# A change to a kernel

A Trainium2 kernel in raw Bass. Each change is traced through the code before it is run; then its result is given, and at the end why.

## The inputs

From the reference program:

~~~python
D_MODEL = 1024
BATCH = 1
SEQ = 1024
DEPTH = 2
GRID_W = 64
CTX_LEN = 256
D_MIX = 1024
HEAD_DIM = 64
EPS = 1e-6
A_GROUPS = 4
A_WIDTH = A_GROUPS * HEAD_DIM
CHUNK = 128
B_HEADS = 8
B_KV_HEADS = 2
B_GROUP = B_HEADS // B_KV_HEADS
B_WIDTH = B_HEADS * HEAD_DIM
B_KV_WIDTH = B_KV_HEADS * HEAD_DIM
Q_BLOCK = 128
ATTN_SCALE = HEAD_DIM ** -0.5
ROPE_THETA = 10000.0
HALF_ROT = HEAD_DIM // 2
ROPE_FREQS = HALF_ROT // 2
C_HEADS = 4
C_WIDTH = C_HEADS * HEAD_DIM
M_CHUNK = 128
F_BIAS_LO = 3.0
F_BIAS_HI = 6.0
SPLIT_SIZES = (A_WIDTH, A_WIDTH, A_WIDTH,
               B_WIDTH, B_KV_WIDTH, B_KV_WIDTH, B_WIDTH,
               C_WIDTH, C_WIDTH, C_WIDTH, C_WIDTH, C_WIDTH, 4 * C_HEADS)
D_IN = 3 * A_WIDTH + 2 * B_WIDTH + 2 * B_KV_WIDTH + 5 * C_WIDTH + 4 * C_HEADS
DEPTH_2 = 1
GLA_HEADS = 4
GLA_DK = 128
GLA_DV = 256
GLA_RANK = 16
GLA_TAU = 16.0
GLA_CHUNK = 64
GLA_QK = GLA_HEADS * GLA_DK
GLA_V = GLA_HEADS * GLA_DV
RET_HEADS = 4
RET_DK = 128
RET_DV = 256
def setup_inputs(seed=0):
    out = dict(first_inputs(seed))
    for name, value in second_inputs(seed + 1).items():
        if name != "x":
            out[name + "_2"] = value
    return out
def setup_inputs(seed=0):
    import zlib
    import numpy as np
    out = dict(_drawn_inputs(seed))
    spreads = {}
    factors = {'b_s': 8.0,
     'g_q': 8.0,
     'g_k': 8.0,
     'g_head': 5.52,
     'b_router_group_2': 3.547,
     'b_router_expert_2': 3.763}
    for name, (base, spread) in spreads.items():
        noise = np.random.default_rng([zlib.crc32(name.encode()), seed]).standard_normal(out[name].shape)
        drawn = base * np.exp(spread * noise) if base else spread * noise
        out[name] = __import__('jax').numpy.asarray(drawn.astype(out[name].dtype))
    for name, factor in factors.items():
        out[name] = (out[name] * factor).astype(out[name].dtype)
    return out
~~~

## The kernel

This version passes the check below. Parts that the changes do not touch are left out, as marked.

~~~python
from contextlib import ExitStack
import numpy as np
import concourse.bass as bass
from concourse import mybir
F32 = mybir.dt.float32
I32 = mybir.dt.int32
U32 = mybir.dt.uint32
ALU = mybir.AluOpType
ACT = mybir.ActivationFunctionType
AX = mybir.AxisListType.X
NC_T = 2
NL_T = 8
NT = NC_T + NL_T
T = NT * 128
# ... lines 15 to 26 left out
    def by(self, *key):
        self.n += self.step
        assert self.at.setdefault(key, self.n) == self.n, key
        return self.sem, self.step
    def of(self, *key):
        return self.sem, (self.at[key] if self.counted else self.at.get(key, 1))
# ... lines 33 to 39 left out
    def seq(self, e, ins):
        self.n += 1
        ins.then_inc(self.sem, 1)
        e.wait_ge(self.sem, self.n)
# ... lines 44 to 57 left out
def mm(e, out, pairs):
    n = len(pairs)
    for i, (l, r) in enumerate(pairs):
        ins = e.matmul(out, l, r, start=(i == 0), stop=(i == n - 1))
    return ins
def turn(e, pairs, idn):
    for o, i in pairs:
        ins = e.transpose(o, i, idn)
    return ins
def tile(t):
    return slice(t * 128, (t + 1) * 128)
# ... lines 69 to 72 left out
        self.arena, self.at = arena, 0
# ... lines 74 to 83 left out
def lockstep(units):
    units = list(units)
    while units:
        units = [u for u in units if next(u, units) is not units]
def staggered(units):
    before = None
    for u in units:
        for x in (u, before, u, before):
            if x is not None:
                next(x, None)
        before = u
    next(before, None)
    next(before, None)
def program(nc, I, out):
    with ExitStack() as ctx:
        arena = ctx.enter_context(nc.sbuf_tensor("arena", [128, ARENA], F32))
        psum = ctx.enter_context(nc.psum_tensor("psum", [128, 8, 512], F32))
# ... lines 101 to 106 stand in the diff
            s = Signal(ctx.enter_context(nc.semaphore(name)), step)
            every.append(s)
# ... lines 109 to 113 left out
        def landed(name):
            return signal(name, 16)
        P = [psum[:, i, :] for i in range(8)]
# ... lines 117 to 122 left out
        vo, ao, go = own("vector_step"), own("scalar_step"), own("gpsimd_step")
# ... lines 124 to 129 left out
        def all_met(e, stage):
            for n in met:
                e.wait_ge(*met[n].of(stage))
        al = Arena(arena)
        ident, ones, sel4, bsel, small = al(128), al(128), al(4, 128), al(128), al(64)
# ... lines 135 to 163 left out
        proj, turned, prod = signal("pe_projected"), signal("pe_turned"), signal("pe_multiplied")
        acop, aexp, arst = signal("a_copied"), signal("a_exponentials"), signal("a_rstd")
        vsta, vcop, vmul = signal("v_statistics"), signal("v_copied"), signal("v_products")
        gmul = signal("g_products")
        const_in, stage_in = landed("constants_landed"), landed("stage_constants_landed")
        rows_in = [landed(f"rows_landed{t}") for t in range(NT)]
        stored = [landed(f"rows_stored{i}") for i in range(2)]
        rope_in = [landed(f"rope_landed{i}") for i in range(2)]
        hn_out = [landed(f"hn_stored{i}") for i in range(NL_T)]
        xg_in = [landed(f"tokens_landed{i}") for i in range(3)]
        dn_in = [landed(f"down_landed{i}") for i in range(4)]
        yb_out = [landed(f"block_stored{i}") for i in range(3)]
# ... lines 176 to 181 stand in the diff
                             (gns[:, 2, :], I["norm_mix"]), (nf, I["norm_ffn"]), (badd[0], I["b_ada"][0]),
# ... lines 183 to 190 left out
        def v_setup(e):
            e.memset(ones, 1.0).then_inc(*vmul.by("ones"))
            e.memset(bsel, 0.0)
            e.memset(sel4, 0.0).then_inc(*vmul.by("sel"))
# ... lines 195 to 201 left out
        def a_setup(e):
            e.wait_ge(*const_ready())
            for i in range(2):
                if i:
                    e.wait_ge(*vmul.of("silu", 0))
                e.activation(ctmp, cvec[:, i], ACT.Exp, scale=-1.0).then_inc(*aexp.by("silu", i))
        def ada_src(n, g):
            return I["w_ada"][n][g] if n < 2 else I["w_ada2"][g]
        def g_pad(e, n, pad):
            go.seq(e, e.memset(pad, 0.0))
            e.wait_ge(*vmul.of("silu", 0 if n < 2 else 1))
            e.tensor_copy(pad[:, :, 0:2], cvec[:, 0 if n < 2 else 1]).then_inc(*gmul.by("pad", n))
        def pe_ada(e, n, g, pad, bank):
            w = weight(("ada", n, g), 512)
            e.wait_ge(*w_ready(("ada", n, g)))
            e.wait_ge(*gmul.of("pad", n))
# ... lines 218 to 222 left out
        def v_ada_row(e, n, g, mrow, bank):
# ... lines 224 to 226 left out
            e.tensor_copy(mrow, bank.rearrange("p (j c) -> p j c", j=4)).then_inc(*vcop.by("ada", n, g))
        def pe_ada_turn(e, n, g, mrow, bank):
            e.wait_ge(*vcop.of("ada", n, g))
# ... lines 230 to 237 left out
        al.at = top
        xnT, Y = al(8, T), al(NT, 1024)
        AM, gates_b = al(8, 2), al(16)
# ... lines 241 to 257 left out
        def pe_ada0(e):
            e.wait_ge(*const_ready())
            e.wait_ge(*vmul.of("ones"))
# ... lines 261 to 267 left out
        def v_am(e, l):
            X, xT, scale, M, ss, sq = norm_parts(l)
# ... lines 270 to 276 left out
        def a_norm(e, l):
            X, xT, scale, bias, ss, sq = norm_parts(l)
# ... lines 279 to 289 left out
            for t in range(NT):
                v = 1 if t < NC_T else 0
                e.wait_ge(*turned.of("norm", l, t, 0))
                for j in range(4):
                    ins = e.activation(xT[:, j, tile(t)], P[2 * (t % 4)][:, tile(j)], ACT.Identity,
                                       bias=bias[:, j, v:v + 1], scale=scale[:, j, v:v + 1])
                ins.then_inc(*acop.by("norm", l, t))
        def v_norm(e, l):
            X, xT, scale, bias, ss, sq = norm_parts(l)
            e.wait_ge(*arst.of("ss", l))
            e.tensor_scalar(ss, ss, 1.0 / 1024, 1e-6, ALU.mult, ALU.add).then_inc(*vsta.by("norm", l))
# ... lines 301 to 313 left out
        def g_norm(e, l):
            X, xT, scale, bias, ss, sq = norm_parts(l)
# ... lines 316 to 319 left out
        def pe_norm(e, l):
            X, xT, scale, bias, ss, sq = norm_parts(l)
# ... lines 322 to 328 left out
        al.at = keep
# ... lines 330 to 334 left out
        def gm_pair(l, p):
            return [t for t in (2 * p, 2 * p + 1) if t in tiles_of(l)]
# ... lines 337 to 372 left out
        def a_gm(e, l):
            for p in range(NT // 2 + 1):
                if p:
# ... lines 376 to 391 left out
                    for t in ts:
                        e.wait_ge(*vsta.of("gmzlog", l, t))
                        e.activation(t4a[:, t % 2, :], t4a[:, t % 2, :], ACT.Exp).then_inc(*aexp.by("gmzs", l, t))
                if p < NT // 2:
                    for t in (2 * p, 2 * p + 1):
                        e.wait_ge(*proj.of("gm1", l, t))
                        e.activation(KV[:, t, :], P[t % 2][:, 256:512], ACT.Copy).then_inc(*acop.by("kv", l, t))
                        if t in tiles_of(l):
# ... lines 400 to 405 left out
                            e.activation(vu[:, t % 4, :], P[2 + t % 2], ACT.Copy).then_inc(*acop.by("gmx", l, t))
# ... lines 407 to 465 left out
        def v_gm(e, l):
            for p in range(NT // 2):
                lockstep([v_gm_tile(e, l, t) for t in gm_pair(l, p)])
        al.at = keep
# ... lines 470 to 476 stand in the diff
            all_met(e, ("gm", l))
            e.dma_start(rope, I["k_rope1"]).then_inc(*stage_in.by("rope", l))
            e.dma_start(gqk[:, 0, :], I["g_q"][l].partition_broadcast(128)).then_inc(*stage_in.by("g_q", l))
            e.dma_start(gqk[:, 1, :], I["g_k"][l].partition_broadcast(128)).then_inc(*stage_in.by("qk", l))
            load_w(e, ("in", l, 5), I["w_in"][5][l], 512, proj.of("gm1", l, NT - 1))
        def qk_parts(t, kind):
            n = 2 if kind == "k" else 8
            x_ = KV[:, t, 0:128] if kind == "k" else qs[:, t % 4, :]
            y_, z_, st = t1b[:, t % 2, 0:64 * n], t2b[:, t % 2, 0:64 * n], stb[:, t % 2, 0:n]
            return n, x_, y_, z_, st
        def qk_kinds(l, t):
            return ("k", "q") if t in tiles_of(l) else ("k",)
        def pe_qk(e, l):
            w = weight(("in", l, 2), 512)
            e.wait_ge(*w_ready(("in", l, 2)))
            def tail(t):
                yield
# ... lines 494 to 500 stand in the diff
                    e.wait_ge(*vmul.of("qk", l, t, "q"))
                    if t - 2 in tiles_of(l):
                        e.wait_ge(*acop.of("qT", l, t - 2))
                    turn(e, [(P[4 + t % 2][:, tile(j)], qs[:, t % 4, tile(j)]) for j in range(4)], ident
# ... lines 505 to 516 left out
        def a_qk(e, l):
            def norm(t, kind):
                n, x_, y_, z_, st = qk_parts(t, kind)
                e.wait_ge(*vsta.of("qk", l, t, kind))
                ao.seq(e, e.activation(st, st, ACT.Ln))
                e.activation(st, st, ACT.Exp, scale=-0.5).then_inc(*arst.by("qk", l, t, kind))
            for p in range(NT // 2 + 1):
                ts, before = (2 * p, 2 * p + 1), (2 * p - 2, 2 * p - 1)
                if p < NT // 2:
                    for t in ts:
                        if t in tiles_of(l):
# ... lines 528 to 530 left out
                            e.activation(qs[:, t % 4, :], P[t % 2], ACT.Copy).then_inc(*acop.by("q", l, t))
                if p:
                    for t in before:
                        e.wait_ge(*turned.of("k", l, t))
                        e.activation(kT[:, :, tile(t)], P[2 + t % 2][:, 0:256].rearrange("p (g t) -> p g t", g=2),
                                     ACT.Copy).then_inc(*acop.by("kT", l, t))
                    for t in before:
                        if t in tiles_of(l):
                            e.wait_ge(*turned.of("q", l, t))
# ... lines 540 to 558 stand in the diff
                    x5 = x_.rearrange("p (h r s f) -> p h r s f", h=n, r=2, s=2)
                    z5 = z_.rearrange("p (h r s f) -> p h r s f", h=n, r=2, s=2)
                    s5 = rope[:, t - NC_T, 64:128].rearrange("p (r s f) -> p r s f", r=2, s=2)
                    e.wait_ge(*vsta.of("qkn", l, t, kind))
                    e.wait_ge(*stage_in.of("qk", l))
                    for r in range(2):
                        for s in range(2):
# ... lines 566 to 574 stand in the diff
                n, x_, y_, z_, st = qk_parts(t, kind)
                x3 = x_.rearrange("p (h d) -> p h d", h=n)
                y3 = y_.rearrange("p (h d) -> p h d", h=n)
                e.wait_ge(*gmul.of("sq", l, t, kind))
                m = vo.did(e.tensor_reduce(st, y3, AX, ALU.add))
                yield
                e.wait_ge(*m)
                e.tensor_scalar(st, st, 1.0 / 64, 1e-6, ALU.mult, ALU.add).then_inc(*vsta.by("qk", l, t, kind))
                yield
                e.wait_ge(*arst.of("qk", l, t, kind))
                m = vo.did(e.tensor_tensor(x3, x3, bc(st, 64), ALU.mult))
                yield
                e.wait_ge(*m)
                ins = e.tensor_tensor(x3, x3, mid(gqk[:, 0 if kind == "q" else 1, :], n), ALU.mult)
                if t >= NC_T:
                    ins.then_inc(*vsta.by("qkn", l, t, kind))
                    yield
                    e.wait_ge(*vsta.of("qkn", l, t, kind))
                    m = vo.did(e.tensor_tensor(y3, x3, mid(rope[:, t - NC_T, 0:64], n), ALU.mult))
                    yield
                    e.wait_ge(*m)
                    e.wait_ge(*gmul.of("rot", l, t, kind))
                    ins = e.tensor_tensor(x_, y_, z_, ALU.add)
                ins.then_inc(*vmul.by("qk", l, t, kind))
# ... lines 599 to 615 stand in the diff
            e.wait_ge(*w_ready(("in", l, 5)))
            for t in gm_pair(l, p):
                for n, w in ((0, w3), (1, w5)):
                    if t - 1 in tiles_of(l):
                        e.wait_ge(*vmul.of("gate", l, t - 1, n))
                    mm(e, P[6 + n], [(xnT[:, k, tile(t)], w[:, k, :]) for k in range(8)]
                       ).then_inc(*proj.by("gate", l, t, n))
        def a_gate(e, l, p):
            for t in gm_pair(l, p):
                t1, t2 = t1g[:, t % 2, :], t2g[:, t % 2, :]
                for n, x, x1 in ((0, t1, t1), (1, t2, t2[:, 0:256])):
                    e.wait_ge(*proj.of("gate", l, t, n))
                    if t - 2 in tiles_of(l):
                        e.wait_ge(*vmul.of("gate", l, t - 2, n))
# ... lines 630 to 635 stand in the diff
                e.wait_ge(*aexp.of("gate", l, t, 0))
                v_logsig(e, t1, P[6], t1).then_inc(*vsta.by("gatelog", l, t, 0))
                e.wait_ge(*aexp.of("gates", l, t, 0))
                e.tensor_tensor(Y[:, t, 256:768], P[6], t1, ALU.mult).then_inc(*vmul.by("gate", l, t, 0))
                e.wait_ge(*aexp.of("gate", l, t, 1))
                vo.seq(e, v_logsig(e, t2, P[7], t2))
                e.tensor_tensor(t2[:, 0:256], t2[:, 0:256], t2[:, 256:512], ALU.add).then_inc(*vsta.by("gatelog", l, t, 1))
# ... lines 643 to 648 stand in the diff
        mrow1 = KV[:, 0:4, 0:128]
# ... lines 650 to 678 left out
        def pe_att(e, l):
            units = att_units(l)
# ... lines 681 to 684 left out
            def turn_P(u, g):
                take(g % 2)
                n = att_tiles(l, u) * 128
                turn(e, [(P[5 + g % 2][:, tile(2 * j + r)], Pm[:, u % 2, r * n + (2 * g + j) * 128:r * n + (2 * g + j + 1) * 128])
                         for j in range(2) for r in range(2)], ident).then_inc(*turned.by("P", l, u, g))
                bank_free[g % 2] = copied_P(l, u, g)
            def turn_values(u):
                e.wait_ge(*acop.of("values", l, u))
                take(1)
                turn(e, [(P[6][:, 0:128], Of[:, u % 2, :])], ident).then_inc(*turned.by("values", l, u))
                bank_free[1] = vmul.of("att", l, u)
            for u in range(len(units) + 2):
                if u < len(units):
# ... lines 698 to 701 left out
                    for r, a_, b_ in score_parts(l, u):
                        if (r, a_, n) == (1, 0, T):
                            e.wait_ge(*prod.of("scores", l, u, 0, T))
                        ins = e.matmul(att_scores(l, u, r)[:, a_:b_], qT[64 * r:64 * r + 64, h // 2, tile(t)],
                                       kT[64 * r:64 * r + 64, h // 4, a_:b_], start=True, stop=True)
                        if (r, b_) in ((0, T), (0, n - 256), (1, 256)) or n < T:
                            ins.then_inc(*prod.by("scores", l, u, r, b_))
# ... lines 709 to 741 left out
        def v_att(e, l):
            units = att_units(l)
            for u in range(len(units) + 2):
# ... lines 745 to 759 left out
                if 0 < u <= len(units):
                    for g in range(3, att_tiles(l, u - 1) // 2):
                        e.wait_ge(*turned.of("P", l, u - 1, g))
                        e.tensor_copy(PT[:, half(g)], P[5 + g % 2]).then_inc(*vcop.by("PT", l, u - 1, g))
# ... lines 764 to 778 left out
        def a_att(e, l):
            units = att_units(l)
            for u in range(len(units) + 1):
                if u:
                    for g in range(min(3, att_tiles(l, u - 1) // 2)):
                        e.wait_ge(*turned.of("P", l, u - 1, g))
                        e.activation(PT[:, half(g)], P[5 + g % 2], ACT.Copy).then_inc(*acop.by("PT", l, u - 1, g))
                if u < len(units):
                    n, st = att_tiles(l, u) * 128, sts[:, u % 4, :]
                    if u > 1:
                        e.wait_ge(*turned.of("P", l, u - 2, att_tiles(l, u - 2) // 2 - 1))
                    for r in range(2):
                        e.wait_ge(*vsta.of("att", l, u, r))
                        e.activation(Pm[:, u % 2, r * n:(r + 1) * n], att_scores(l, u, r), ACT.Exp, bias=st[:, 2 + r:3 + r],
                                     scale=0.125, accum_out=st[:, 4 + r:5 + r]).then_inc(*aexp.by("att", l, u, r))
                if u:
# ... lines 795 to 798 left out
                    e.activation(Of[:, v % 2, :], P[7][:, 0:128], ACT.Copy).then_inc(*acop.by("values", l, v))
        al.at = keep
        kc, va, qkT = al(NT, 256), al(NT, 4, 65), al(4, T)
        graw, gcol, LILF = al(2, 256), al(2, 2, 64), al(2, T)
# ... lines 803 to 819 stand in the diff
            e.wait_ge(*w_ready(("in", l, 4)))
            e.wait_ge(*w_ready(("in", l, 6)))
# ... lines 822 to 870 stand in the diff
            return l < DEPTH - 1 or c >= NC_T
        def rows4(d):
            return slice(32 * d, 32 * d + 4)
# ... lines 874 to 907 stand in the diff
                to, frm, m3 = by_chunk(stack[r, :]), by_chunk(NM[r, :]), by_chunk(M[r, :])
# ... lines 909 to 916 left out
                ins = e.tensor_tensor(by_chunk(stack[64 + 32 * d:68 + 32 * d, :]), by_chunk(Wd[r, :]),
# ... lines 918 to 923 stand in the diff
                ins = e.tensor_tensor(dx[r], bc(ends, 4), mid(ident[r, 32 * d:32 * d + 4], NT), ALU.mult)
            ins.then_inc(*vsta.by("ends", l))
# ... lines 926 to 935 stand in the diff
                e.activation(colA[:, c0:c0 + n], P[c0 // 4][:, 0:n * 128].rearrange("p (c g x) -> p c g x", c=n, g=4)[:, :, :, 0:4],
                             ACT.Exp)
# ... lines 938 to 940 left out
            for d in range(2):
                e.activation(colM[:, :, d, :], m3[:, :, 32 * d:32 * d + 4], ACT.Exp, scale=-1.0)
# ... lines 943 to 947 left out
        def pe_gates(e, l):
            e.wait_ge(*vsta.of("nm", l))
# ... lines 950 to 953 left out
            e.wait_ge(*vsta.of("stack", l))
# ... lines 955 to 966 left out
        def g_gates(e, l):
            e.memset(stack, 0.0).then_inc(*gmul.by("stack", l))
# ... lines 969 to 971 left out
        def g_keys(e, l, d, n):
            c = scan_order(d)[n]
            if n < NT - 1:
                e.tensor_tensor(kw[:, d, n % 2, :].rearrange("p (h n) -> p h n", h=4),
                                kc[:, c, :].rearrange("p (h n) -> p h n", h=4), bc(colA[:, c, 2 + d, :], 64), ALU.mult
                                ).then_inc(*gmul.by("kw", l, d, n))
        def second(d, n):
            m = scan_order(1 - d).index(scan_order(d)[n])
            return m if m < n else None
        def step_of(l, d, n):
            c = scan_order(d)[n]
# ... lines 983 to 996 stand in the diff
                for j in range(2):
                    for r in range(2):
                        p = 64 * r
                        e.matmul(pr[r][:, tile(j)], qkT[p:p + 64, 2 + j, cs], qkT[p:p + 64, j, cs], start=True, stop=True)
# ... lines 1001 to 1021 left out
            if n < NT - 1:
                kw3 = kw[:, d, n % 2, :].rearrange("p (h n) -> p h n", h=4)
                e.wait_ge(*gmul.of("kw", l, d, n))
                for h in range(4):
                    p, j = 64 * (h % 2), h // 2
                    ins = e.matmul(pO[p:p + 64, 260 + j * 65:325 + j * 65], kw3[:, h, :], va[:, c, h, :], start=True, stop=True)
            ins.then_inc(*prod.by("out", l, d, n))
            yield
# ... lines 1030 to 1047 stand in the diff
                    ins = e.tensor_tensor(n4[:, :, r, :], pr[r][:, 256:386].rearrange("p (j n) -> p j n", j=2), bc(g2, 65), ALU.mult)
                ins.then_inc(*vmul.by("inter", l, d, n))
            yield
            if full:
                e.wait_ge(*aexp.of("arg", l, d, n))
                for r in range(2):
                    D4 = Dm[:, d, :].rearrange("p (j r t) -> p j r t", j=2, r=2)[:, :, r, :]
# ... lines 1055 to 1066 left out
            if full:
                e.wait_ge(*vmul.of("inter", l, d, n))
                e.tensor_tensor(nd[:, d, :], pO[:, 0:260], nd[:, d, :], ALU.add).then_inc(*vmul.by("num", l, d, n))
# ... lines 1070 to 1082 left out
            if full and second(d, n) is not None:
                e.wait_ge(*gmul.of("sq", l, d, n))
                vo.seq(e, e.tensor_reduce(s_[:, 4:8], sqb[:, d, :].rearrange("p (h n) -> p h n", h=4), AX, ALU.add))
                e.tensor_scalar(s_[:, 4:8], s_[:, 4:8], 1.0 / 64, 1e-6, ALU.mult, ALU.add).then_inc(*vsta.by("hn", l, d, n))
        def a_step(e, l, d, n):
            c, cs, full, full1 = step_of(l, d, n)
            if full:
                e.wait_ge(*vsta.of("arg", l, d, n))
                for h in range(4):
                    ins = e.activation(Dm[:, d, tile(h)], Dm[:, d, tile(h)], ACT.Exp, bias=colW[:, c, d, h:h + 1])
                ins.then_inc(*aexp.by("arg", l, d, n))
# ... lines 1094 to 1097 left out
            if full and second(d, n) is not None:
# ... lines 1099 to 1101 left out
                e.activation(s_, s_, ACT.Exp, scale=-0.5).then_inc(*arst.by("hn", l, d, n))
        def g_step(e, l, d, n):
            c, cs, full, full1 = step_of(l, d, n)
# ... lines 1105 to 1111 left out
            if full and second(d, n) is not None:
# ... lines 1113 to 1115 left out
                e.tensor_tensor(sqb[:, d, :], HF[:, c, :], HF[:, c, :], ALU.mult).then_inc(*gmul.by("sq", l, d, n))
            yield
            if full and second(d, n) is not None:
# ... lines 1119 to 1121 left out
                e.wait_ge(*stage_in.of("g_head", l))
                go.seq(e, e.tensor_tensor(HF[:, c, :], HF[:, c, :], gh, ALU.mult))
                e.tensor_tensor(Y[:, c, 768:1024], HF[:, c, :], Y[:, c, 768:1024], ALU.mult).then_inc(*gmul.by("y", l, d, n))
# ... lines 1125 to 1132 left out
        al.at = top
        yT = al(8, T)
        al.at = keep
# ... lines 1136 to 1249 left out
        al.at = top
# ... lines 1251 to 1254 left out
        al.at = work
# ... lines 1256 to 1268 left out
        al.at = work
# ... lines 1270 to 1335 left out
        def a_gla_in(e, h):
            e.wait_ge(*stage_in.of("wlr", h))
            for d, b_ in ((0, bf), (1, bb)):
                for n, (a0, a1) in enumerate(COLS3):
                    e.wait_ge(*proj.of("z", h, d, n))
                    e.activation(b_[:, a0:a1], P[3 * d + n][:, 0:a1 - a0], ACT.Identity,
                                 bias=bz[:, 4 * d + h:4 * d + h + 1]).then_inc(*acop.by("z", h, d, n))
# ... lines 1343 to 1375 left out
        def gla_sums(d):
            b_ = bb if d else bf
# ... lines 1378 to 1524 left out
        def pe_gla_out(e, h, c):
            hf, cc, i = (c - NC_T) // 4, (c - NC_T) % 4, c % 2
            yield
            b, cs = P[3 + i][:, 0:256], tile(cc)
# ... lines 1529 to 1645 left out
        al.at = ret_work
# ... lines 1647 to 1694 left out
        al.at = ret_work
# ... lines 1696 to 1938 left out
        al.at = ret_work
# ... lines 1940 to 2021 left out
        def a_hn(e):
            for t in range(NL_T):
                e.wait_ge(*turned.of("hn", t, 0))
                for j in range(4):
                    ins = e.activation(OT[:, j, tile(t)], P[2 * (t % 4)][:, tile(j)], ACT.Identity,
                                       bias=MOD2[:, 24 + j, 0:1], scale=AF[:, j:j + 1])
# ... lines 2028 to 2036 left out
        al.at = ret_work
# ... lines 2038 to 2237 left out
        def a_turn(e, n):
# ... lines 2239 to 2241 left out
            for j in range(4):
                ins = e.activation(xb[n % 2][:, j, :], P[0][:, tile(j)], ACT.Identity, bias=MOD2[:, 24 + j, 0:1],
                                   scale=AF[:, j:j + 1])
# ... lines 2245 to 2314 left out
        al.at = ret_work
# ... lines 2316 to 2541 left out
def second_inputs(r, x):
# ... lines 2543 to 2549 left out
    part = [np.arange(o[i], o[i + 1]) for i in range(12)]
    gq, gk, gv, gg, lf, lb, rq, rk, rv, rg, mg, mr = part
# ... lines 2552 to 2578 left out
def _constants():
# ... lines 2580 to 2592 left out
    r["k_mneg"] = np.tile(neg, (1, 1, 4))
    rst = np.ones((128, T), np.float32)
# ... lines 2595 to 2619 left out
    lf, lb = np.log1p(-np.exp2(-5.0 - h)), np.log1p(-np.exp2(-5.5 - h))
# ... lines 2621 to 2698 left out
~~~

## The check

Each version is built for the chip and then run in the instruction-level simulator with its race detector on. The run must end, and the outputs must be finite and agree with the reference within bounds. A version can fail by a data race, a semaphore race, a deadlock, NaN or inf, wrong values, a read of memory that it has not written, or a refusal by the build. The simulator fills memory that was never written with NaN and refuses most reads of bytes that still belong to an earlier tile.

## Change 1, to the kernel above

~~~diff
--- before.py
+++ after.py
@@ -101,6 +101,7 @@
         X1 = nc.dram_tensor("x1_scratch", [T, 1024], F32, kind="Internal").ap()
         X2 = nc.dram_tensor("x2_scratch", [1024, 1024], F32, kind="Internal").ap()
         HN = nc.dram_tensor("hn_scratch", [1024, 1024], F32, kind="Internal").ap()
+        NMD = nc.dram_tensor("gate_rows_scratch", [8, T], F32, kind="Internal").ap()
         YB = nc.dram_tensor("yb_scratch", [NB * 128, 1024], F32, kind="Internal").ap()
         every = []
         def signal(name, step=1):
@@ -176,6 +177,8 @@
         y1_in = [landed(f"first_rows_landed{i}") for i in range(NL_T)]
         y2_in = [landed(f"second_rows_landed{i}") for i in range(3)]
         fin_out = landed("output_stored")
+        nm_out = landed("gate_rows_stored")
+        nm_in = [landed(f"gate_rows_landed{i}") for i in range(4)]
         def sp_setup(e):
             for dst, src in ((ident, I["k_ident"]),
                              (gns[:, 0, :], I["g_norm"][0]), (gns[:, 1, :], I["g_norm"][1]),
@@ -470,7 +473,7 @@
         KV, kT, qT = al(NT, 256), al(2, T), al(4, T)
         mark = al.at
         rope, gqk = al(NL_T, 128), al(2, 64)
-        qs, t1b, t2b, kds, stb = al(4, 512), al(2, 512), al(2, 512), al(2, 2, 128), al(2, 16)
+        qs, t1b, t2b, kds, stb = al(4, 512), al(2, 512), al(2, 512), al(4, 2, 128), al(2, 16)
         t1g, t2g = al(2, 512), al(2, 512)
         def sp_qk(e, l):
             load_w(e, ("in", l, 3), I["w_in"][3][l], 512, proj.of("gm0", l, NT - 1))
@@ -494,7 +497,7 @@
                 e.wait_ge(*vcop.of("kdup", l, t))
                 if t - 2 >= 0:
                     e.wait_ge(*acop.of("kT", l, t - 2))
-                turn(e, [(P[2 + t % 2][:, tile(g)], kds[:, t % 2, g, :]) for g in range(2)], ident
+                turn(e, [(P[2 + t % 2][:, tile(g)], kds[:, t % 4, g, :]) for g in range(2)], ident
                      ).then_inc(*turned.by("k", l, t))
                 yield
                 if t in tiles_of(l):
@@ -540,19 +543,24 @@
                             e.activation(qT[:, :, tile(t)], P[4 + t % 2].rearrange("p (g t) -> p g t", g=4), ACT.Copy
                                          ).then_inc(*acop.by("qT", l, t))
                 if p < NT // 2:
-                    for kind in ("k", "q"):
+                    if p == 0:
                         for t in ts:
-                            if kind in qk_kinds(l, t):
-                                norm(t, kind)
-                    a_gate(e, l, p)
+                            norm(t, "k")
+                    for t in gm_pair(l, p):
+                        norm(t, "q")
+                    units = a_gate(e, l, p)
+                    next(units, None)
+                    if p + 1 < NT // 2:
+                        for t in (2 * p + 2, 2 * p + 3):
+                            norm(t, "k")
+                    next(units, None)
         def g_qk(e, l):
             def part(t, kind):
                 n, x_, y_, z_, st = qk_parts(t, kind)
                 if kind == "q":
-                    e.wait_ge(*vmul.of("qk", l, t, "k"))
                     e.wait_ge(*acop.of("q", l, t))
-                elif t >= 2:
-                    e.wait_ge(*vmul.of("qk", l, t - 2, qk_kinds(l, t - 2)[-1]))
+                if t >= 2 or kind == "q":
+                    e.wait_ge(*(vmul.of("qk", l, t, "k") if kind == "q" else vmul.of("qk", l, t - 2, qk_kinds(l, t - 2)[-1])))
                 e.tensor_tensor(y_, x_, x_, ALU.mult).then_inc(*gmul.by("sq", l, t, kind))
                 yield
                 if t >= NC_T:
@@ -566,9 +574,11 @@
                             ins = e.tensor_tensor(z5[:, :, r, s, :], x5[:, :, r, 1 - s, :], mid(s5[:, r, s, :], n), ALU.mult)
                     ins.then_inc(*gmul.by("rot", l, t, kind))
                 yield
+            lockstep([part(t, "k") for t in (0, 1)])
             for p in range(NT // 2):
-                for kind in ("k", "q"):
-                    lockstep([part(t, kind) for t in (2 * p, 2 * p + 1) if kind in qk_kinds(l, t)])
+                lockstep([part(t, "q") for t in gm_pair(l, p)])
+                if p + 1 < NT // 2:
+                    lockstep([part(t, "k") for t in (2 * p + 2, 2 * p + 3)])
         def v_qk(e, l):
             e.wait_ge(*stage_in.of("qk", l))
             def part(t, kind):
@@ -599,17 +609,21 @@
                 yield
                 if kind == "k":
                     k3 = KV[:, t, 0:128].rearrange("p (g d) -> p g d", g=2)
-                    kd4 = kds[:, t % 2].rearrange("p g (r d) -> p g r d", r=2)
+                    kd4 = kds[:, t % 4].rearrange("p g (r d) -> p g r d", r=2)
                     e.wait_ge(*vmul.of("qk", l, t, "k"))
-                    if t >= 2:
-                        e.wait_ge(*turned.of("k", l, t - 2))
+                    if t >= 4:
+                        e.wait_ge(*turned.of("k", l, t - 4))
                     e.tensor_copy(kd4[:, :, 0, :], k3)
                     e.tensor_copy(kd4[:, :, 1, :], k3).then_inc(*vcop.by("kdup", l, t))
                     yield
+            lockstep([part(t, "k") for t in (0, 1)])
             for p in range(NT // 2):
-                for kind in ("k", "q"):
-                    lockstep([part(t, kind) for t in (2 * p, 2 * p + 1) if kind in qk_kinds(l, t)])
-                v_gate(e, l, p)
+                lockstep([part(t, "q") for t in gm_pair(l, p)])
+                units = v_gate(e, l, p)
+                next(units, None)
+                if p + 1 < NT // 2:
+                    lockstep([part(t, "k") for t in (2 * p + 2, 2 * p + 3)])
+                next(units, None)
         def pe_gate(e, l, p):
             w3, w5 = weight(("in", l, 3), 512), weight(("in", l, 5), 512)
             e.wait_ge(*w_ready(("in", l, 3)))
@@ -630,6 +644,7 @@
                     a_log1p(e, x, P[6 + n]).then_inc(*aexp.by("gate", l, t, n))
                     e.wait_ge(*vsta.of("gatelog", l, t, n))
                     e.activation(x1, x1, ACT.Exp).then_inc(*aexp.by("gates", l, t, n))
+                yield
         def v_gate(e, l, p):
             for t in gm_pair(l, p):
                 t1, t2 = t1g[:, t % 2, :], t2g[:, t % 2, :]
@@ -643,6 +658,7 @@
                 e.wait_ge(*aexp.of("gates", l, t, 1))
                 e.tensor_tensor(Y[:, t, 768:1024], P[7][:, 256:512], t2[:, 0:256], ALU.mult
                                 ).then_inc(*vmul.by("gate", l, t, 1))
+                yield
         al.at = mark
         Pm, PT, sts = al(2, 2 * T), al(2 * T), al(4, 8)
         Of, pad1 = al(2, 128), al(8, 32)
@@ -803,17 +819,17 @@
         LI, LF = LILF[0:36, 0, :], LILF[0:36, 1, :]
         C0, kw, nd, colW, gh = al(2, 2, 130), al(2, 2, 256), al(2, 260), al(NT, 2, 4), al(256)
         colA, colM, dec1, dx, scst = al(NT, 4, 4), al(NT, 2, 4), al(2, NT, 2), al(NT, 4), al(2, 8)
-        gb = gates_b[0:36]
+        gb, B_, M_ = gates_b[0:36], al(T), al(T)
         al.at = top
-        B_, M_, stack, rst, HF = al(T), al(T), al(T), al(T), al(NT, 256)
+        stack, HF, NMb = al(T), al(NT, 256), al(2, 2, 512)
         mneg, Dm, sqb = al(2, 512), al(2, 512), al(2, 256)
         assert al.at <= top + 8 * T
         B, M, NM, Wd = B_[0:36, :], M_[0:36, :], B_[0:36, :], LI
         def sp_ml(e, l):
             e.wait_ge(*vmul.of("gb", l))
+            e.dma_start(gh, I["g_head"][l].partition_broadcast(128)).then_inc(*stage_in.by("g_head", l))
             for d in range(2):
                 e.dma_start(gb[32 * d:32 * d + 4, 1 - d:5 - d], I["b_gates"][l]).then_inc(*stage_in.by("b_gates", l, d))
-            e.dma_start(gh, I["g_head"][l].partition_broadcast(128)).then_inc(*stage_in.by("g_head", l))
             load_w(e, ("out", l, 1), I["w_out"][l][1], 512, proj.of("ml4", l, NT - 1))
         def pe_ml(e, l):
             w4, w6 = weight(("in", l, 4), 512), weight(("in", l, 6), 272)
@@ -822,49 +838,113 @@
             for t in range(NT):
                 i = t % 2
                 if t >= 2:
-                    e.wait_ge(*vcop.of("mlv", l, t - 2))
-                mm(e, P[i], [(xnT[:, k, tile(t)], w4[:, k, :]) for k in range(8)]).then_inc(*proj.by("ml4", l, t))
-                if t >= 2:
                     e.wait_ge(*acop.of("mlg", l, t - 2))
                 mm(e, P[2 + i][:, 0:272], [(xnT[:, k, tile(t)], w6[:, k, :]) for k in range(8)]
                    ).then_inc(*proj.by("ml6", l, t))
-                e.wait_ge(*acop.of("mlg", l, t))
-                if t >= 2:
-                    e.wait_ge(*vcop.of("mlqk", l, t - 2))
-                turn(e, [(P[4 + i][:, tile(j)], graw[:, i, tile(j)]) for j in range(2)] +
-                     [(P[4 + i][:, tile(2 + j)], kc[:, t, tile(j)]) for j in range(2)], ident
-                     ).then_inc(*turned.by("mlqk", l, t))
-                if t >= 2:
-                    e.wait_ge(*acop.of("mlif", l, t - 2))
-                turn(e, [(P[6 + i][0:64, tile(j)], gcol[:, i, j, :]) for j in range(2)], ident
-                     ).then_inc(*turned.by("mlif", l, t))
-        def a_ml(e, l):
+                if t:
+                    pe_ml_gates(e, l, t - 1)
             for t in range(NT):
                 i = t % 2
+                if t >= 2:
+                    e.wait_ge(*vcop.of("mlv", l, t - 2))
+                mm(e, P[i], [(xnT[:, k, tile(t)], w4[:, k, :]) for k in range(8)]).then_inc(*proj.by("ml4", l, t))
+                if t:
+                    pe_ml_keys(e, l, t - 1)
+                else:
+                    pe_ml_gates(e, l, NT - 1)
+            pe_ml_keys(e, l, NT - 1)
+        def pe_ml_gates(e, l, t):
+            i = t % 2
+            e.wait_ge(*acop.of("mlg", l, t))
+            if t >= 2:
+                e.wait_ge(*vcop.of("mlq", l, t - 2))
+                e.wait_ge(*acop.of("mlif", l, t - 2))
+            turn(e, [(P[6 + i][0:64, tile(j)], gcol[:, i, j, :]) for j in range(2)], ident
+                 ).then_inc(*turned.by("mlif", l, t))
+            turn(e, [(P[4 + i][:, tile(j)], graw[:, i, tile(j)]) for j in range(2)], ident
+                 ).then_inc(*turned.by("mlq", l, t))
+        def pe_ml_keys(e, l, t):
+            i = t % 2
+            e.wait_ge(*acop.of("mlk", l, t))
+            if t >= 2:
+                e.wait_ge(*vcop.of("mlkT", l, t - 2))
+            else:
+                e.wait_ge(*vcop.of("mlq", l, NT - 2 + t))
+            turn(e, [(P[4 + i][:, tile(j)], kc[:, t, tile(j)]) for j in range(2)], ident).then_inc(*turned.by("mlk", l, t))
+        def a_ml(e, l):
+            for t in range(NT + 1):
+                if t < NT:
+                    i = t % 2
+                    e.wait_ge(*proj.of("ml6", l, t))
+                    if t >= 2:
+                        e.wait_ge(*turned.of("mlq", l, t - 2))
+                    else:
+                        e.wait_ge(*gmul.of("gcol", l))
+                    e.activation(gcol[:, i].rearrange("p g (d x) -> p g d x", d=2)[:, :, :, 0:4],
+                                 P[2 + i][:, 256:272].rearrange("p (g d h) -> p g d h", g=2, d=2), ACT.Copy)
+                    e.activation(graw[:, i, :], P[2 + i][:, 0:256], ACT.Copy).then_inc(*acop.by("mlg", l, t))
+                if t:
+                    u = t - 1
+                    e.wait_ge(*turned.of("mlif", l, u))
+                    e.activation(LILF[0:64, :, tile(u)], P[6 + u % 2][0:64, 0:256].rearrange("p (g t) -> p g t", g=2), ACT.Copy
+                                 ).then_inc(*acop.by("mlif", l, u))
+            for t in range(NT):
                 e.wait_ge(*proj.of("ml4", l, t))
-                e.activation(kc[:, t, :], P[i][:, 0:256], ACT.Copy, scale=0.125).then_inc(*acop.by("mlk", l, t))
-                e.wait_ge(*proj.of("ml6", l, t))
-                if t >= 2:
-                    e.wait_ge(*turned.of("mlif", l, t - 2))
-                else:
-                    e.wait_ge(*gmul.of("gcol", l))
-                e.activation(gcol[:, i].rearrange("p g (d x) -> p g d x", d=2)[:, :, :, 0:4],
-                             P[2 + i][:, 256:272].rearrange("p (g d h) -> p g d h", g=2, d=2), ACT.Copy)
-                e.activation(graw[:, i, :], P[2 + i][:, 0:256], ACT.Copy).then_inc(*acop.by("mlg", l, t))
-                e.wait_ge(*turned.of("mlif", l, t))
-                e.activation(LILF[0:64, :, tile(t)], P[6 + i][0:64, 0:256].rearrange("p (g t) -> p g t", g=2), ACT.Copy
-                             ).then_inc(*acop.by("mlif", l, t))
+                e.activation(kc[:, t, :], P[t % 2][:, 0:256], ACT.Copy, scale=0.125).then_inc(*acop.by("mlk", l, t))
+                if t == 0:
+                    e.wait_ge(*vsta.of("lf", l))
+                    ao.seq(e, e.activation(B, LF, ACT.Abs))
+                    ao.seq(e, e.activation(B, B, ACT.Exp, scale=-1.0))
+                    e.activation(B, B, ACT.Ln, bias=1.0).then_inc(*aexp.by("soft", l))
         def v_ml(e, l):
             e.memset(gates_b, 0.0).then_inc(*vmul.by("gb", l))
+            e.memset(M, 0.0)
             e.memset(va[:, :, :, 64:65], 1.0)
             for t in range(NT):
-                i = t % 2
+                e.wait_ge(*turned.of("mlq", l, t))
+                e.tensor_copy(qkT[:, 0:2, tile(t)], P[4 + t % 2][:, 0:256].rearrange("p (g t) -> p g t", g=2)
+                              ).then_inc(*vcop.by("mlq", l, t))
+            rows_ = v_gate_rows(e, l)
+            next(rows_)
+            for t in range(NT):
                 e.wait_ge(*acop.of("mlk", l, t))
-                e.tensor_copy(va[:, t, :, 0:64], P[i][:, 256:512].rearrange("p (h d) -> p h d", h=4)
+                e.tensor_copy(va[:, t, :, 0:64], P[t % 2][:, 256:512].rearrange("p (h d) -> p h d", h=4)
                               ).then_inc(*vcop.by("mlv", l, t))
-                e.wait_ge(*turned.of("mlqk", l, t))
-                e.tensor_copy(qkT[:, :, tile(t)], P[4 + i].rearrange("p (g t) -> p g t", g=4)
-                              ).then_inc(*vcop.by("mlqk", l, t))
+                e.wait_ge(*turned.of("mlk", l, t))
+                e.tensor_copy(qkT[:, 2:4, tile(t)], P[4 + t % 2][:, 0:256].rearrange("p (g t) -> p g t", g=2)
+                              ).then_inc(*vcop.by("mlkT", l, t))
+                next(rows_, None)
+            for _ in rows_:
+                pass
+        def v_gate_rows(e, l):
+            e.wait_ge(*acop.of("mlif", l, NT - 1))
+            e.wait_ge(*stage_in.of("b_gates", l, 1))
+            e.tensor_scalar(LF, LF, gb[:, 3:4], None, ALU.add).then_inc(*vsta.by("lf", l))
+            vo.seq(e, e.tensor_scalar(LI, LI, gb[:, 1:2], None, ALU.add))
+            yield
+            e.wait_ge(*aexp.of("soft", l))
+            vo.seq(e, e.scalar_tensor_tensor(LF, LF, 0.0, B, ALU.min, ALU.subtract))
+            yield
+            for d in range(2):
+                r = rows4(d)
+                def view(ap, a_, b_):
+                    return ap[r, b_ - 1:a_ - 1 if a_ else None:-1] if d else ap[r, a_:b_]
+                for c in range(NT):
+                    ins = e.tensor_tensor_scan(view(B_, 128 * c, 128 * c + 128), ones[r, 0:128],
+                                               view(LILF[:, 1, :], 128 * c, 128 * c + 128), 0.0, ALU.mult, ALU.add)
+                    if c == NT // 2 - 1:
+                        yield
+                vo.seq(e, ins)
+                yield
+                init = 0.0
+                for a_, b_ in ((0, NC_T * 128), (NC_T * 128, T)):
+                    vo.seq(e, e.tensor_tensor_scan(view(M_, a_, b_), view(LILF[:, 1, :], a_, b_), view(LILF[:, 0, :], a_, b_),
+                                                   init, ALU.add, ALU.max))
+                    init = M_[r, a_:a_ + 1] if d else M_[r, b_ - 1:b_]
+                yield
+            vo.seq(e, e.tensor_tensor(Wd, LI, B, ALU.subtract))
+            e.tensor_tensor(NM, B, M, ALU.subtract).then_inc(*vsta.by("nm", l))
+            e.wait_ge(*vsta.of("nm", l))
         def scan_order(d):
             return list(range(NT)) if d == 0 else list(range(NC_T))[::-1] + list(range(NC_T, NT))[::-1]
         def emits(l, c):
@@ -874,34 +954,28 @@
         def by_chunk(ap):
             return ap.rearrange("p (c t) -> p c t", c=NT)
         def sp_gates(e, l):
+            all_met(e, ("ml", l))
             if l == 0:
                 e.wait_ge(*vmul.of("sel"))
                 for d in range(2):
                     e.dma_start(sel4[rows4(d)], I["k_sel4"]).then_inc(*stage_in.by("sel4", d))
                     e.dma_start(bsel[rows4(d)], I["k_bsel"]).then_inc(*stage_in.by("bsel", d))
-            all_met(e, ("ml", l))
             e.dma_start(mneg[:, 0, :], I["k_mneg"][0]).then_inc(*stage_in.by("mneg0", l))
-            e.dma_start(mneg[:, 1, :], I["k_mneg"][1]).then_inc(*stage_in.by("mneg1", l))
-            e.dma_start(rst[0:36, :], I["k_rst"][0:36, :]).then_inc(*stage_in.by("gates", l))
+            e.dma_start(mneg[:, 1, :], I["k_mneg"][1]).then_inc(*stage_in.by("gates", l))
+            e.wait_ge(*vsta.of("nm", l))
+            for d in range(2):
+                e.dma_start(NMD[4 * d:4 * d + 4, :], NM[rows4(d), :]).then_inc(*nm_out.by(l, d))
+            e.wait_ge(*nm_out.of(l, 1))
+            for n in range(NT):
+                for d in range(2):
+                    c = scan_order(d)[n]
+                    if emits(l, c):
+                        if n >= 2 and emits(l, scan_order(d)[n - 2]):
+                            e.wait_ge(*vsta.of("arg", l, d, n - 2))
+                        e.dma_start(NMb[:, d, n % 2, :].rearrange("p (h t) -> p h t", h=4),
+                                    NMD[4 * d:4 * d + 4, tile(c)].partition_broadcast(128)
+                                    ).then_inc(*nm_in[2 * d + n % 2].by(l, d, n))
         def v_gates(e, l):
-            e.wait_ge(*stage_in.of("gates", l))
-            e.tensor_scalar(LF, LF, gb[:, 3:4], None, ALU.add).then_inc(*vsta.by("lf", l))
-            vo.seq(e, e.tensor_scalar(LI, LI, gb[:, 1:2], None, ALU.add))
-            e.wait_ge(*aexp.of("soft", l))
-            vo.seq(e, e.scalar_tensor_tensor(LF, LF, 0.0, B, ALU.min, ALU.subtract))
-            for d in range(2):
-                r = rows4(d)
-                def view(ap, a_, b_):
-                    return ap[r, b_ - 1:a_ - 1 if a_ else None:-1] if d else ap[r, a_:b_]
-                vo.seq(e, e.tensor_tensor_scan(view(B_, 0, T), rst[r, :], view(LILF[:, 1, :], 0, T), 0.0, ALU.mult, ALU.add))
-                init = 0.0
-                for a_, b_ in ((0, NC_T * 128), (NC_T * 128, T)):
-                    vo.seq(e, e.tensor_tensor_scan(view(M_, a_, b_), view(LILF[:, 1, :], a_, b_), view(LILF[:, 0, :], a_, b_),
-                                                   init, ALU.add, ALU.max))
-                    init = M_[r, a_:a_ + 1] if d else M_[r, b_ - 1:b_]
-            vo.seq(e, e.tensor_tensor(Wd, LI, B, ALU.subtract))
-            e.tensor_tensor(NM, B, M, ALU.subtract).then_inc(*vsta.by("nm", l))
-            e.wait_ge(*vsta.of("nm", l))
             e.wait_ge(*gmul.of("stack", l))
             for d in range(2):
                 r = rows4(d)
@@ -918,6 +992,7 @@
                                       bc(frm[:, :, 0 if d else 127], 128), ALU.add)
             ins.then_inc(*vsta.by("stack", l))
             e.wait_ge(*vsta.of("stack", l))
+            e.wait_ge(*stage_in.of("gates", l))
             for d in range(2):
                 r = rows4(d)
                 ends = by_chunk(stack[r, :])[:, :, 0 if d else 127]
@@ -926,10 +1001,6 @@
             e.memset(C0, 0.0).then_inc(*vmul.by("state", l, 2))
             e.wait_ge(*vmul.of("state", l, 2))
         def a_gates(e, l):
-            e.wait_ge(*vsta.of("lf", l))
-            ao.seq(e, e.activation(B, LF, ACT.Abs))
-            ao.seq(e, e.activation(B, B, ACT.Exp, scale=-1.0))
-            e.activation(B, B, ACT.Ln, bias=1.0).then_inc(*aexp.by("soft", l))
             for c0 in range(0, NT, 4):
                 n = min(4, NT - c0)
                 e.wait_ge(*turned.of("cols", l, c0))
@@ -983,14 +1054,9 @@
             return c, tile(c), emits(l, c), n > 0 and emits(l, scan_order(d)[n - 1])
         def pe_step(e, l, d, n):
             c, cs, full, full1 = step_of(l, d, n)
-            r4, (pA, p0, p1, pO) = rows4(d), P[4 * d:4 * d + 4]
+            p0, p1, pO = P[4 * d:4 * d + 3]
             pr = (p0, p1)
             if full:
-                if full1:
-                    e.wait_ge(*vsta.of("arg", l, d, n - 1))
-                for h in range(4):
-                    ins = e.matmul(pA[:, tile(h)], sel4[r4, h, :], NM[r4, cs], start=True, stop=True)
-                ins.then_inc(*prod.by("arg", l, d, n))
                 if full1:
                     for r in range(2):
                         e.wait_ge(*vmul.of("weighted", l, d, n - 1, r))
@@ -1030,18 +1096,19 @@
             yield
         def v_step(e, l, d, n):
             c, cs, full, full1 = step_of(l, d, n)
-            pA, p0, p1, pO = P[4 * d:4 * d + 4]
+            p0, p1, pO = P[4 * d:4 * d + 3]
             pr, s_ = (p0, p1), scst[:, d, :]
             n3 = nd[:, d, :].rearrange("p (h n) -> p h n", h=4)
             n4 = nd[:, d, :].rearrange("p (j r n) -> p j r n", j=2, r=2)
             H3 = HF[:, c, :].rearrange("p (h n) -> p h n", h=4)
             if full:
-                e.wait_ge(*prod.of("arg", l, d, n))
+                e.wait_ge(*nm_in[2 * d + n % 2].of(l, d, n))
+                e.wait_ge(*stage_in.of("gates", l))
                 if full1:
                     e.wait_ge(*prod.of("out", l, d, n - 1))
                 if n == 0 or not full1:
                     e.wait_ge(*aexp.of("cols", l))
-                e.tensor_tensor(Dm[:, d, :], pA, mneg[:, d, :], ALU.add).then_inc(*vsta.by("arg", l, d, n))
+                e.tensor_tensor(Dm[:, d, :], NMb[:, d, n % 2, :], mneg[:, d, :], ALU.add).then_inc(*vsta.by("arg", l, d, n))
                 for r in range(2):
                     g2 = colA[:, c, d, :].rearrange("p (j r) -> p j r", r=2)[:, :, r]
                     e.wait_ge(*prod.of("sc", l, d, n, 1))
~~~

### Trace

1. The diff in order.
- Adds DRAM `NMD` [8, T], `nm_out` and four `nm_in` semaphores.
- `kds` grows from two to four slots, in `pe_qk` and `v_qk`.
- `a_qk` and `v_qk` start the k work of pair p+1 between the two gate units of pair p, and `g_qk` takes it after the q work of pair p; `a_gate` and `v_gate` become generators.
- `B_` and `M_` move from `top` to the `keep` region; `rst` goes; `NMb` is added.
- `sp_ml` issues `g_head` before `b_gates`.
- `pe_ml`, `a_ml` and `v_ml` run all of w6, then all of w4; the gate row scans move into `v_ml`.
- `sp_gates` stores NM and loads broadcast rows; `v_gates` and `a_gates` shrink.
- `pe_step` and `v_step` lose `pA`; the banks become P[4d], P[4d+1], P[4d+2].

2. Space under `top`: stack 1280 + HF 2560 + NMb 2048 + mneg 1024 + Dm 1024 + sqb 512 = 8448, against 8*T = 10240, so the assert holds. From `keep`, ml is now 16344 + 2560 = 18904 floats, where qk was 18080 and is now 18592. The stage maximum of these two grows by 824 floats (3.3 KB). `ARENA` and the weight slots are left out, so no total can be formed.

3. Can four `kds` slots be overwritten early? k(4) writes slot 0 after `turned.of("k", l, 0)`, and k(9) writes slot 1 after turned 5. PE reads `kds[:, t % 4]` after `kdup` t. Closed by the t - 4 wait.

4. Shared `t1b`, `t2b`, `stb` (t % 2): g's k(2) waits `vmul qk(0, "q")`, or `"k"` in layer 1, where tiles 0 and 1 emit no q. Both come after v's last read of that slot. g's q(t) waits `vmul qk(t, "k")` and `acop q`. For `stb`, v has waited `arst` and its own seq before k(t+2) reduces into it. The slots are safe.

5. Is there a cycle around the gates? In pair p the orders are: g: q pair, k pair p+1; v: q pair, gate 2p, k pair p+1, gate 2p+1; a: q norms, gate 2p, k norms, gate 2p+1. v's k(2p+2) needs `turned k(2p-2)`. ACT already waits for that at the top of trip p, before its gate work, so PE must supply it without gate p. PE holding at gate 2p+1 needs only `vmul gate(2p)`, already given. For layer 1, p = 0, the gate generator is empty and `next(units, None)` returns. At p = 4 no k pair follows. No cycle.

6. `pe_ml` first loop. t=0: ml6 into P2. t=1: ml6 into P3, gates(0) into P6 and P4. t=2: waits mlg 0, ml6 into P2, gates(1). t=9: gates(8). ACT at t waits `turned mlq` t-2, issued after mlif t-2 on PE; the Trainium skill's TensorE page says matmuls complete in program order, so both gcol and graw reads are over. v copies mlq from P4/P5, and PE waits mlq t-2 before reuse.

7. Second loop. t=0: ml4 into P0, gates(9). t=1: ml4 into P1, keys(0) after mlk 0 and mlq 8. t=2: waits mlv 0, then keys(1) after mlq 9. keys(9) comes last after mlkT 7. ACT after mlk 0 waits `lf`; v gives it after mlif 9, which needs gates(9), issued before any mlk wait. v then waits turned mlk 0, supplied after ml4 1, and only then waits `soft`. No cycle. P0/P1 are read by ACT, then by v behind `acop mlk`, so no bank conflict arises.

8. Values of the rows. `M` is zeroed over 36 partitions, and B comes from Abs over 36, so NM = B - M has no unwritten rows. The old scan used `rst` resets; the new one starts each 128-column chunk at 0.0 with factor `ones`. For d=1, chunk 0 uses `127:None:-1`, and chunk 9 `1279:1151:-1`. Chunks are independent, so their issue order is free. The last is followed by `vo.seq` before M's scan; VectorE is strict FIFO. B is rewritten only after `soft` and after the LF step has been waited for.

9. Early `b_gates` wait: could other DMAs fill it? Within the stage the order is g_head, b0, b1, so the wait for b1 takes the full sum. sel4, bsel and mneg follow `all_met(("ml", l))`, which comes after v's wait. `g_head` now has a lower count; g reaches it through v's products, themselves behind b1 and `gates`, so gh has landed.

10. `sp_gates`: waits `nm`, stores rows 0:4 and 32:36, and waits both completions (32 for layer 0, 64 for layer 1) before reading DRAM. The Trainium skill's DMA page demands exactly this full-count wait. Loads: n=0,1 fill both slots of each d; n=2 waits `arg` 0. Each `nm_in` has one DMA in flight, since v's arg n-2 follows its landing wait. Layer 1 begins at n=2 for both d, and n=4 waits arg 2. n=9 waits arg 7. No cycle: load n needs only step n-2. The shape is [128, 4, 128] on both sides. The content is NM's row h, as the sel4 product gave if `k_sel4` is a plain row selector; its definition is left out.

11. `rst`, sel4 and mneg waits: v waits `gates` before `dx` and in each full `v_step`; bsel users behind `ends` inherit it. The sel4 matmul is gone. Whether left-out PE lines use sel4 sooner is not visible.

12. Banks: in layer 0 the old step wrote P0, P1, P2 straight away at n=0, so whatever protects cols there still does. In layer 1, n=0 now writes pO = P2 instead of P3, behind `gmul kw`, which reads colA and so follows the cols reads. P6 for d=1 likewise has `kw` ahead; what else P6 held lies in left-out lines. Dm's overwrite has `prod out` n-1; PE's overwrite of p0/p1 keeps the `weighted` wait. The lost `arg` wait guarded only pA.

13. B_ and M_ lie in memory of the previous stage, yet v already writes va there at the same point of `v_ml`; ACT's B write follows v's `lf`. SP's NM store has landed before SP goes on.

14. Weighing: no printed line breaks. The riskiest new access is the NMb refill, closed by `e.wait_ge(*vsta.of("arg", l, d, n - 2))`. The remaining doubts are total space and the unseen use of bank P6. The forecast is a pass.

Verdict before the run: it passes the check (chance of passing: 77 in 100).

### Result

The version passed the check. It also gave the right result on a Trainium2 chip.

## Why change 1 passed

A near version read memory that it had not written, or went out of bounds:

~~~text
RuntimeError: Attempt to read data for sbuf tensor arena (id: 6) accessed memory that's partially uninitialized
~~~

From that version to this one:

~~~diff
--- before.py
+++ after.py
@@ -899,4 +899,5 @@
         def v_ml(e, l):
             e.memset(gates_b, 0.0).then_inc(*vmul.by("gb", l))
+            e.memset(M, 0.0)
             e.memset(va[:, :, :, 64:65], 1.0)
             for t in range(NT):
~~~

The easiest break is `e.tensor_tensor(NM, B, M, ALU.subtract)`, which reads all 36 partitions of `M`, while the scans write `M_` only through `rows4(d)`: partitions 0 to 3 and 32 to 35. Partitions 4 to 31 of `B` are filled by ACT's `activation(B, LF, ACT.Abs)`; for `M` only `e.memset(M, 0.0)` fills them.

The old layout put `M_` under `top`, in bytes that also carry `xnT`, so those partitions held finite leftovers. The change moves `M_` behind `scst` and `B_` in the `keep` region, at floats 17624 to 18904 counted from `keep`. The printed qk stage ends at 18592 and attention at 18464, so the last 312 floats lie past both.

The near version differs by the memset alone, and its message says `arena` was "partially uninitialized". The message does not name the instruction; the subtraction over the unscanned partitions is the likely first reader. The rule that decides is the check's: a read of unwritten memory by an arithmetic instruction such as this subtraction fails, even where the values go unused. `NMD` takes only `NM[rows4(d), :]`.

The memset stands ahead of the scans on the same engine, and `v_gate_rows` waits through `vo.seq` on VectorE instructions that come after the memset before it issues them, so it cannot wipe their rows.

The trace in hindsight. The forecast was right. Step 8 decided it: "`M` is zeroed over 36 partitions", so `NM` reads no unwritten row. That is exactly the line the near version lacks.

Step 13 is false in "B_ and M_ lie in memory of the previous stage": `M_` ends at 18904 floats, while the printed qk and attention layouts end at 18592 and 18464. Its last 312 floats lie past both.

Step 14 named the `NMb` refill as riskiest; the near run points to `M` instead.

Step 2 left total space open, step 10 the form of `k_sel4`, step 11 the unseen users of `sel4`, and step 12 bank P6, all on left-out lines. The pass settles that the build fits, the values agree and no race was found there.

To carry over. When a buffer moves to another arena region, compare the partitions each instruction reads with those its writers cover, and check whether old neighbours had been filling the gap at the old address.
